# Two-layer block step: modulated attention, then gated bidirectional linear recurrence

A Trainium2 kernel in Tile, and a series of changes to it. Each change is traced through the code, then its result is given.

The kernel normalises and modulates five 128-token tiles, runs an attention layer of 16 query heads over 4 key/value heads, then a gated recurrent layer, and writes outputs, cache rows and final states. The projections read their activations from SBUF as the pair `hi` and `lo`, most of their weights stream through the four `raw` slots of `rawp` into the `wh`/`wl` ring, and `mm3` sums three PE products per block in PSUM. While the attention projections run, `background` advances the generator `gemv`, which computes the second layer's shift and scale, mostly on the vector engine. Attention is a software pipeline over `items`: at index n, `step_s` scores item n, `step_t` transposes item n - 3, `step_v` multiplies item n - 4 by the values (an item with m = 0 or 2 together with the one after it), and `step_q` loads and transposes later queries and keys. Dependences recorded on the tiles order the engines, and tiles of one tag take their slots in the order of their first writes.

## The inputs

The reference program's inputs, by name, type and shape:

~~~text
x_prompt: float32 [1, 128, 2048]
x_sample: float32 [1, 512, 2048]
c: float32 [1, 2048]
cache_k: float32 [1, 1, 256, 4, 128]
cache_v: float32 [1, 1, 256, 4, 128]
state_lru: float32 [1, 1, 2, 2048]
c_ctx: float32 [2048]
w_mod: float32 [2, 2048, 6144]
b_mod: float32 [2, 6144]
g_pre: float32 [2, 2048]
g_post: float32 [2, 2048]
w_in_attn: float32 [1, 2048, 5120]
q_norm: float32 [1, 128]
k_norm: float32 [1, 128]
w_out_attn: float32 [1, 2048, 2048]
w_in_lru: float32 [1, 2048, 4096]
conv_w: float32 [1, 4, 2048]
conv_b: float32 [1, 2048]
w_rg_a: float32 [1, 2, 8, 256, 256]
b_rg_a: float32 [1, 2, 2048]
w_rg_x: float32 [1, 2, 8, 256, 256]
b_rg_x: float32 [1, 2, 2048]
lru_lambda: float32 [1, 2, 2048]
w_out_lru: float32 [1, 2048, 2048]
~~~

## The kernel

This version passes the check below.

~~~python
import math
from contextlib import ExitStack
import concourse.bass as bass
import concourse.tile as tile
from concourse import mybir
from concourse.masks import make_identity
from concourse._compat import with_exitstack
F32 = mybir.dt.float32
F32R = mybir.dt.float32r
BF16 = mybir.dt.bfloat16
AF = mybir.ActivationFunctionType
ALU = mybir.AluOpType
AX = mybir.AxisListType
PSUM = bass.MemoryType.PSUM
D = 2048
KT = 16
NL = 512
NP = 128
TW = 644
TH = TW // 2
PO = 514
TE = PO + NP
TOFF = [0, 128, 256, 384, PO]
PAIRS = [(0, 1), (2, 3), (4,)]
NH = 16
NKV = 4
HD = 128
EPS = 1e-6
QSCALE = HD ** -0.5
NORM = "dadad"
AHEAD = 3
QV = (1, 2, 3)
QO = (2, 2, 3)
PB = 4
GATE2 = (1, 2, 5)
GATE1 = (3, 4, 5, 6)
NB1 = 2
LAST = [[(0, 1)], [(2, 3), (4,)]]
@with_exitstack
def hybrid_step(ctx: ExitStack, tc: tile.TileContext, i, o):
    nc = tc.nc
    V, S, G, PE, SY = nc.vector, nc.scalar, nc.gpsimd, nc.tensor, nc.sync
    mult, add, sub = ALU.mult, ALU.add, ALU.subtract
    def pool(name, bufs, space=None, stack=None):
        kw = {} if space is None else {"space": space}
        return (stack or ctx).enter_context(
            tc.tile_pool(name=name, bufs=bufs, reuse_waits="tile", **kw))
    cst = pool("cst", 1)
    actp = pool("actp", 1)
    rawp = pool("rawp", 4)
    ring = pool("ring", 3)
    small = pool("small", 2)
    pss = ExitStack()
    ps = pool("psA", 2, PSUM, stack=pss)
    psG = pool("psG", 1, PSUM, stack=pss)
    g_s = [tc.dram_tile([128, TW], F32, name=f"g_s{h}") for h in range(NH)]
    q_s = tc.dram_tile([NL + NP, D], F32, name="q_s")
    k_s = tc.dram_tile([NL + NP, 512], F32, name="k_s")
    v_s = tc.dram_tile([NL + NP, 512], F32, name="v_s")
    x1_s = [tc.dram_tile([128, D], F32, name=f"x1_s{m}") for m in range(5)]
    y_s = [tc.dram_tile([128, TW], F32, name=f"y_s{k}") for k in range(KT)]
    def ps1():
        return ps.tile([128, 512], F32, name="p1", tag="p1")
    def psd():
        return ps.tile([128, 2, 512], F32, name="pd", tag="pd")
    hi = actp.tile([128, KT, TW], F32R, name="hi")
    lo = actp.tile([128, KT, TW], F32R, name="lo")
    for t in (hi, lo):
        for a, b in ((NL, PO), (TE, TW)):
            G.memset(t[:, :, a:b].bitcast(F32), 0.0)
    ident = cst.tile([128, 128], F32, name="ident")
    make_identity(nc, ident)
    ones = cst.tile([128, 128], F32R, name="ones")
    V.memset(ones.bitcast(F32), 1.0)
    sel = cst.tile([128, 2, 2], F32R, name="sel")
    V.memset(sel.bitcast(F32), 0.0)
    for c in range(2):
        V.memset(sel[:, c, c:c + 1].bitcast(F32), 1.0)
    sel4 = cst.tile([128, 2], F32, name="sel4")
    V.tensor_reduce(sel4, ident.rearrange("p (j q) -> p q j", q=32)[:, :2], axis=AX.X, op=add)
    def load_cols(name, parts, n_cols=128):
        rows = cst.tile([128, 128], F32, name="vr", tag="vr", bufs=2)
        r = 0
        for ap in parts:
            n = ap.shape[0]
            SY.dma_start(rows[r:r + n], ap)
            r += n
        p = ps1()
        PE.transpose(p[:, :r], rows[:r], ident[:r, :r])
        t = cst.tile([128, n_cols], F32, name=name)
        V.tensor_copy(t[:, :r], p[:, :r])
        return t
    def fold(ap):
        return ap.rearrange("(a f) -> a f", f=128)
    def fold2(ap):
        return ap.rearrange("l (a f) -> (l a) f", f=128)
    VD = load_cols("VD", [fold(i["c"][0]), fold(i["c_ctx"])], 32)
    cT = cst.tile([128, KT, 2], F32, name="cT")
    sg = small.tile([128, 32], F32, name="sg", tag="sg")
    S.activation(sg, VD, AF.Sigmoid)
    V.tensor_tensor(cT.rearrange("p k c -> p c k"), VD.rearrange("p (c k) -> p c k", c=2),
                    sg.rearrange("p (c k) -> p c k", c=2), op=mult)
    ce = cst.tile([128, 32], F32, name="ce")
    ct = cst.tile([128, 32], F32, name="ct")
    def lam_setup():
        lam = VC[:, 64:96]
        n = small.tile([128, 32], F32, name="ln", tag="l0")
        e = small.tile([128, 32], F32, name="le", tag="l1")
        w = small.tile([128, 32], F32, name="lw", tag="l2")
        p = small.tile([128, 32], F32, name="lp", tag="l3")
        V.tensor_scalar(n, lam, -1.0, None, op0=mult)
        V.tensor_tensor(n, n, lam, op=ALU.max)
        S.activation(e, n, AF.Exp, scale=-1.0)
        V.tensor_scalar(w, e, 2.0, None, op0=add)
        V.reciprocal(w, w)
        V.tensor_tensor(w, w, e, op=mult)
        V.tensor_tensor(e, w, w, op=mult)
        V.tensor_scalar(p, e, 1.0 / 19, 1.0 / 17, op0=mult, op1=add)
        for j in (15, 13, 11, 9, 7, 5, 3, 1):
            V.tensor_tensor(p, p, e, op=mult)
            V.tensor_scalar(p, p, 1.0 / j, None, op0=add)
        V.tensor_tensor(p, p, w, op=mult)
        V.tensor_scalar(n, lam, 0.0, None, op0=ALU.min)
        V.scalar_tensor_tensor(n, p, -2.0, n, op0=mult, op1=add)
        V.tensor_scalar(ce, n, 8.0, None, op0=mult)
        V.tensor_scalar(ct, n, -4.0, None, op0=mult)
    def rstd_of(ss, n, count, tag):
        v = small.tile([128, n], F32, name="rv", tag=tag + "v")
        r = small.tile([128, n], F32, name="rr", tag=tag + "r")
        a = small.tile([128, n], F32, name="ra", tag=tag + "a")
        V.tensor_scalar(v, ss, 1.0 / count, EPS, op0=mult, op1=add)
        S.activation(a, v, AF.Sqrt)
        V.reciprocal(r, a)
        V.tensor_tensor(a, v, r, op=mult)
        V.tensor_tensor(a, a, r, op=mult)
        V.tensor_scalar(a, a, -0.5, 1.5, op0=mult, op1=add)
        V.tensor_tensor(r, r, a, op=mult)
        return r
    shift = [cst.tile([128, KT, 2], F32, name=f"shift{l}") for l in range(2)]
    scale = [cst.tile([128, KT, 2], F32, name=f"scale{l}") for l in range(2)]
    def load_w(w, row0, nk, col0, n):
        raw = rawp.tile([128, 2048], F32, name="raw", tag="raw")
        rows = w[row0:row0 + nk * 128, col0:col0 + n].rearrange("(k p) n -> p k n", p=128)
        SY.dma_start(raw[:, :nk * n].rearrange("p (k n) -> p k n", k=nk), rows)
        return raw
    def split_w(src):
        n = src.shape[1]
        wh = ring.tile([128, 1024], F32R, name="wh", tag="wh")[:, :n]
        wl = ring.tile([128, 1024], F32R, name="wl", tag="wl")[:, :n]
        with tc.high_priority():
            S.copy(wh, src)
            V.tensor_tensor(wl, src, wh.bitcast(F32), op=sub)
        return wh, wl
    def mm3(out, ah, al, bh, bl, first, last):
        PE.matmul(out, ah, bh, start=first, stop=False)
        PE.matmul(out, ah, bl, start=False, stop=False)
        PE.matmul(out, al, bh, start=False, stop=last)
    def gemm_nat(w, col0, after=None, pairs=PAIRS):
        acc = [psd() for _ in pairs]
        for kb in range(4):
            raw = load_w(w, kb * 512, 4, col0, 512)
            for half in range(2):
                wh, wl = split_w(raw[:, half * 1024:half * 1024 + 1024])
                for (a, ms), k2 in [(x, y) for x in zip(acc, pairs) for y in range(2)]:
                    k = kb * 4 + half * 2 + k2
                    bh, bl = wh[:, k2 * 512:k2 * 512 + 512], wl[:, k2 * 512:k2 * 512 + 512]
                    for j, m in enumerate(ms):
                        mm3(a[:, j], hi[:, k, TOFF[m]:TOFF[m] + 128], lo[:, k, TOFF[m]:TOFF[m] + 128],
                            bh, bl, k == 0, k == KT - 1)
            if after:
                after()
        return acc
    def gemm_T_cols(outs, w, col0, t, after, first):
        for kb in range(2):
            raw = load_w(w, kb * 1024, 8, col0, 256)
            for half in range(2):
                wh, wl = split_w(raw[:, half * 1024:half * 1024 + 1024])
                for f in range(2):
                    for k4 in range(4):
                        k = kb * 8 + half * 4 + k4
                        c = slice(k4 * 256 + f * 128, k4 * 256 + f * 128 + 128)
                        PE.matmul(outs[f], wh[:, c], hi[:, k, t], start=(k == 0 and first[f]), stop=False,
                                  skip_group_check=True)
                        PE.matmul(outs[f], wh[:, c], lo[:, k, t], start=False, stop=False, skip_group_check=True)
                        PE.matmul(outs[f], wl[:, c], hi[:, k, t], start=False, stop=(k == KT - 1),
                                  skip_group_check=True)
            after()
    def gemm_T_part(acc, raw, k0):
        for half in range(2):
            wh, wl = split_w(raw[:, half * 1024:half * 1024 + 1024])
            for f in range(2):
                a = acc[f]
                for k4 in range(4):
                    k = k0 + half * 4 + k4
                    c = slice(k4 * 256 + f * 128, k4 * 256 + f * 128 + 128)
                    for h in range(2):
                        t = slice(h * TH, h * TH + TH)
                        mm3(a[:, h, :TH], wh[:, c], wl[:, c], hi[:, k, t], lo[:, k, t], k == 0, k == KT - 1)
    def gemm_T(w, col0, after=None):
        acc = [psd(), psd()]
        for kb in range(2):
            gemm_T_part(acc, load_w(w, kb * 1024, 8, col0, 256), kb * 8)
            if after:
                after()
        return acc
    w_in = i["w_in_attn"][0]
    xs = ExitStack()
    pa = pool("pa", 1, stack=xs)
    def x_rows(m):
        return i["x_sample"][0, m * 128:m * 128 + 128] if m < 4 else i["x_prompt"][0]
    xn = [pa.tile([128, D], F32, name=f"xn{m}") for m in range(5)]
    c32 = pa.tile([128, KT, 32], F32, name="c32")
    G.memset(c32, 0.0)
    G.tensor_copy(c32[:, :, :2], cT)
    vacc = [psG.tile([128, len(ms), 512], F32, name=f"pg{j}", tag=f"pg{j}") for j, ms in enumerate(PAIRS)]
    def load_x(m):
        ssx = small.tile([128, 1], F32, name="ssx", tag="ssx")
        junk = pa.tile([128, D], BF16, name="junk", tag="junk")
        S.activation(junk, xn[m], AF.Square, accum_out=ssx)
        rx = rstd_of(ssx, 1, D, "rx")
        V.tensor_scalar(xn[m], xn[m], rx, None, op0=mult)
    def gemv0(fb, kb, pm):
        raw = rawp.tile([128, 2048], F32, name="raw", tag="raw")
        r4 = raw.rearrange("p (k a n) -> p k a n", k=4, a=2)
        for a in range(2):
            SY.dma_start(r4[:, :, a], i["w_mod"][0, kb * 512:kb * 512 + 512,
                                                 a * D + fb * 256:a * D + fb * 256 + 256]
                         .rearrange("(k p) n -> p k n", p=128))
        for j in range(4):
            PE.matmul(pm[32 * j:32 * j + 32], c32[:, kb * 4 + j], raw[:, j * 512:j * 512 + 512],
                      start=(kb == 0), stop=(kb == 3))
    def row0(pm):
        row = pa.tile([128, 512], F32, name="row", tag="row", bufs=1)
        S.copy(row, pm)
        return row
    def cols0(fb, pm, row):
        pc = pm[:, :8]
        for b in range(4):
            PE.matmul(pc[:, 2 * b:2 * b + 2], row[:, b * 128:b * 128 + 128], sel4, start=True, stop=True)
        kt = fb * 2
        tmp = small.tile([128, 2, 2, 2], F32, name="mt", tag="mt")
        bm = VA[:, 32:64].rearrange("p (a k) -> p a k", a=2)[:, :, kt:kt + 2]
        V.tensor_tensor(tmp, pc.rearrange("p (a f c) -> p a f c", a=2, f=2),
                        bm.unsqueeze(3).to_broadcast([128, 2, 2, 2]), op=add)
        V.scalar_tensor_tensor(scale[0][:, kt:kt + 2], tmp[:, 1], 1.0,
                               VA[:, kt:kt + 2].unsqueeze(2).to_broadcast([128, 2, 2]), op0=add, op1=mult)
        V.tensor_copy(shift[0][:, kt:kt + 2], tmp[:, 0])
    def put(k, c, src, t):
        sc, sh = scale[0][:, k, c:c + 1], shift[0][:, k, c:c + 1]
        n = t.stop - t.start
        v = pa.tile([128, NL], F32, name="v", tag="v", bufs=2)
        S.activation(hi[:, k, t], src, AF.Identity, scale=sc, bias=sh)
        S.activation(v[:, :n], src, AF.Identity, scale=sc, bias=sh)
        V.tensor_tensor(lo[:, k, t], v[:, :n], hi[:, k, t].bitcast(F32), op=sub)
    def x_t(k):
        p = ps1()
        for m in range(4):
            PE.transpose(p[:, m * 128:m * 128 + 128], xn[m][:, k * 128:k * 128 + 128], ident)
        return p
    def load_wv(fb):
        w = pa.tile([128, 1024], F32, name="wv", tag="wv", bufs=2)
        SY.dma_start(w.rearrange("p (k n) -> p k n", k=2),
                     w_in[fb * 256:fb * 256 + 256, 2560:3072].rearrange("(k p) n -> p k n", p=128))
        return w
    def v_part(fb, k2, toks, w):
        k = fb * 2 + k2
        for m in toks:
            t = slice(TOFF[m], TOFF[m] + 128)
            b = slice(k2 * 512, k2 * 512 + 512)
            mm3(vacc[m // 2][:, m % 2], hi[:, k, t], lo[:, k, t], w[0][:, b], w[1][:, b], k == 0, k == KT - 1)
    VA = load_cols("VA", [fold2(i["g_pre"]), fold2(i["b_mod"])])
    with tc.manual_schedule():
        for m in range(5):
            SY.dma_start(xn[m], x_rows(m))
        for m in range(5):
            load_x(m)
        wv = None
        for n in range(9):
            now = n < 8
            if now:
                pm = ps.tile([128, 512], F32, name="pm", tag="pm", bufs=1)
                gemv0(n, 0, pm)
                wn = load_wv(n)
            if n:
                v_part(n - 1, 0, (0, 1), wv)
            if now:
                gemv0(n, 1, pm)
            if n:
                v_part(n - 1, 0, (2, 3), wv)
            if now:
                gemv0(n, 2, pm)
            if n:
                v_part(n - 1, 0, (4,), wv)
            if now:
                xt = [x_t(n * 2 + f) for f in range(2)]
                wn = split_w(wn)
                gemv0(n, 3, pm)
                row = row0(pm)
            if n:
                v_part(n - 1, 1, (0, 1), wv)
            if now:
                cols0(n, pm, row)
            if n:
                v_part(n - 1, 1, (2, 3, 4), wv)
            if now:
                for f in range(2):
                    put(n * 2 + f, 0, xt[f], slice(0, NL))
                p = ps1()
                for f in range(2):
                    PE.transpose(p[:, f * 128:f * 128 + 128], xn[4][:, (n * 2 + f) * 128:(n * 2 + f) * 128 + 128],
                                 ident)
                for f in range(2):
                    put(n * 2 + f, 1, p[:, f * 128:f * 128 + 128], slice(PO, TE))
                wv = wn
    VB = load_cols("VB", [fold2(i["conv_w"][0]), fold(i["conv_b"][0])], 80)
    VC = load_cols("VC", [fold2(i["b_rg_a"][0]), fold2(i["b_rg_x"][0]), fold2(i["lru_lambda"][0]),
                          fold2(i["state_lru"][0, 0])])
    xs.close()
    xs = ExitStack()
    pb = pool("pb", 1, stack=xs)
    def gemv():
        for part in range(2):
            for half in range(2):
                acc = [pb.tile([128, 1024], F32, name=f"ga{c}", tag=f"ga{c}") for c in range(2)]
                for kb in range(8):
                    w = rawp.tile([128, 2048], F32, name="raw", tag="raw")
                    w2 = w.rearrange("p (k n) -> p k n", k=2)
                    SY.dma_start(w2, i["w_mod"][1, kb * 256:kb * 256 + 256,
                                                part * D + half * 1024:part * D + half * 1024 + 1024]
                                 .rearrange("(k p) n -> p k n", p=128))
                    for k2 in range(2):
                        k = kb * 2 + k2
                        for c in range(2):
                            if k == 0:
                                V.tensor_scalar(acc[c], w2[:, k2], cT[:, k, c:c + 1], None, op0=mult)
                            else:
                                V.scalar_tensor_tensor(acc[c], w2[:, k2], cT[:, k, c:c + 1], acc[c],
                                                       op0=mult, op1=add)
                    yield
                pd_ = psd()
                for c in range(2):
                    ah, al = split_w(acc[c])
                    for j, x in enumerate((ah, al)):
                        for b in range(2):
                            PE.matmul(pd_[:2, b], sel[:, c], x[:, b * 512:b * 512 + 512], start=(c + j == 0),
                                      stop=(c + j == 2))
                row = pb.tile([2, 2, 512], F32, name="row", tag="row")
                S.copy(row, pd_[:2])
                for k in range(8):
                    PE.transpose(pd_[:, 0, 2 * k:2 * k + 2], row[:, k // 4, (k % 4) * 128:(k % 4) * 128 + 128],
                                 ident[:2, :2])
                kt = half * 8
                src = pd_[:, 0, :16].rearrange("p (k c) -> p c k", c=2)
                bcol = VA[:, 80 + part * 16 + kt:80 + part * 16 + kt + 8].unsqueeze(1).to_broadcast([128, 2, 8])
                if part == 0:
                    V.tensor_tensor(shift[1][:, kt:kt + 8].rearrange("p k c -> p c k"), src, bcol, op=add)
                else:
                    tmp = small.tile([128, 2, 8], F32, name="gt", tag="gt")
                    V.tensor_tensor(tmp, src, bcol, op=add)
                    gp = VA[:, 16 + kt:16 + kt + 8].unsqueeze(1).to_broadcast([128, 2, 8])
                    V.scalar_tensor_tensor(scale[1][:, kt:kt + 8].rearrange("p k c -> p c k"), tmp, 1.0,
                                           gp, op0=add, op1=mult)
    gv = gemv()
    credit = [0.0]
    def background():
        credit[0] += 32 / 36
        while credit[0] >= 1:
            credit[0] -= 1
            next(gv, None)
    tab = {}
    for nm in ("rope_cos", "rope_sin"):
        t = pb.tile([128, 4, 128], F32, name=nm)
        SY.dma_start(t, i[nm].rearrange("(m p) d -> p m d", p=128))
        tab[nm] = t
    gains, ropeC, ropeS = {}, {}, {}
    for nm in ("q", "k"):
        g = pb.tile([128, 128], F32, name=f"gain_{nm}")
        src = i[nm + "_norm"]
        SY.dma_start(g, src[0:1, :].to_broadcast([128, 128]))
        if nm == "q":
            V.tensor_scalar(g, g, QSCALE, None, op0=mult)
        gains[nm] = g
        C = pb.tile([128, 4, 128], F32, name=f"ropeC_{nm}")
        V.tensor_tensor(C, tab["rope_cos"], g.unsqueeze(1).to_broadcast([128, 4, 128]), op=mult)
        Sn = pb.tile([128, 4, 2, 2, 32], F32, name=f"ropeS_{nm}")
        s5 = tab["rope_sin"].rearrange("p m (a h e) -> p m a h e", a=2, h=2)
        g4 = g.rearrange("p (a h e) -> p a h e", a=2, h=2)
        for m in range(4):
            for h in range(2):
                V.tensor_tensor(Sn[:, m, :, h], s5[:, m, :, h], g4[:, :, 1 - h], op=mult)
        ropeC[nm], ropeS[nm] = C, Sn
    def norm_rope(acc, nm, dst, extra=None):
        for a, ms in zip(acc, PAIRS):
            n = len(ms)
            qf = pb.tile([128, 2, 512], F32, name="qf", tag="qf", bufs=2)
            qs = pb.tile([128, 2, 512], F32, name="qs", tag="qs", bufs=2)
            S.copy(qf[:, :n], a[:, :n])
            S.activation(qs[:, :n], a[:, :n], AF.Square)
            ss = small.tile([128, 8], F32, name="ss", tag="ss")
            nh = n * 4
            V.tensor_reduce(ss[:, :nh], qs[:, :n].rearrange("p m (h d) -> p (m h) d", d=128), axis=AX.X, op=add)
            r = rstd_of(ss[:, :nh], nh, HD, f"rq{n}")
            qv = qf[:, :n].rearrange("p m (h d) -> p (m h) d", d=128)
            V.tensor_tensor(qv, qv, r.unsqueeze(2).to_broadcast([128, nh, 128]), op=mult)
            if ms[0] < 4:
                t2 = pb.tile([128, 2, 512], F32, name="t2", tag="t2")
                for j, m in enumerate(ms):
                    q3 = qf[:, j].rearrange("p (h d) -> p h d", d=128)
                    V.tensor_tensor(qs[:, j].rearrange("p (h d) -> p h d", d=128), q3,
                                    ropeC[nm][:, m].unsqueeze(1).to_broadcast([128, 4, 128]), op=mult)
                    q5 = qf[:, j].rearrange("p (h a f e) -> p h a f e", h=4, a=2, f=2)
                    t5 = t2[:, j].rearrange("p (h a f e) -> p h a f e", h=4, a=2, f=2)
                    for f in range(2):
                        V.tensor_tensor(t5[:, :, :, f], q5[:, :, :, 1 - f],
                                        ropeS[nm][:, m, :, f].unsqueeze(1).to_broadcast([128, 4, 2, 32]), op=mult)
                V.tensor_tensor(qs, qs, t2, op=add)
            else:
                V.tensor_tensor(qs[:, 0].rearrange("p (h d) -> p h d", d=128),
                                qf[:, 0].rearrange("p (h d) -> p h d", d=128),
                                gains[nm].unsqueeze(1).to_broadcast([128, 4, 128]), op=mult)
                if extra is not None:
                    G.dma_start(extra, qs[:, 0])
            G.dma_start(dst[ms[0] * 128:ms[0] * 128 + n * 128].rearrange("(m p) n -> p m n", p=128), qs[:, :n])
    def g_evac(acc, gb):
        for f in range(2):
            th = pb.tile([128, 2, 512], F32, name="qs", tag="qs", bufs=2)
            gg = pb.tile([128, 2, 512], F32, name="qf", tag="qf", bufs=2)
            S.activation(th[:, :, :TH], acc[f][:, :, :TH], AF.Tanh, scale=0.5)
            V.scalar_tensor_tensor(gg[:, :, :TH], th[:, :, :TH], 1.0, acc[f][:, :, :TH], op0=add, op1=mult)
            G.dma_start(g_s[gb * 2 + f].rearrange("p (h t) -> p h t", h=2), gg[:, :, :TH])
    for a, ms in zip(vacc, PAIRS):
        n = len(ms)
        vf = pb.tile([128, 2, 512], F32, name="qf", tag="qf", bufs=2)
        (V.tensor_copy if ms[0] == 2 else S.copy)(vf[:, :n], a[:, :n])
        G.dma_start(v_s[ms[0] * 128:ms[0] * 128 + n * 128].rearrange("(m p) n -> p m n", p=128), vf[:, :n])
        if ms[0] == 4:
            G.dma_start(o["new_cache_v"], vf[:, 0])
    pss.close()
    ps = pool("ps", 4, PSUM, stack=pss)
    norm_rope(gemm_nat(w_in, 2048, background), "k", k_s, o["new_cache_k"])
    for n in range(4):
        norm_rope(gemm_nat(w_in, n * 512, background), "q", q_s[:, n * 512:n * 512 + 512])
    for gb in range(8):
        g_evac(gemm_T(w_in, 3072 + gb * 256, background), gb)
    for _ in gv:
        pass
    lam_setup()
    xs.close()
    pss.close()
    xs = ExitStack()
    pc_ = pool("pc", 1, stack=xs)
    psS = pool("psS", 2, PSUM, stack=xs)
    psH = pool("psH", 4, PSUM, stack=xs)
    def pst():
        return psS.tile([128, 2, 512], F32, name="sp", tag="sp")
    def psh():
        return psH.tile([128, 512], F32, name="ph", tag="ph")
    def attn_kv(j):
        c = slice(j * 128, j * 128 + 128)
        raw = rawp.tile([128, 2048], F32, name="raw", tag="raw")
        kx = raw[:, :896].rearrange("p (t d) -> p t d", d=128)
        vx = pc_.tile([128, 7, 128], F32, name="vx", tag="vx")
        for x, cache, scr in ((kx, "cache_k", k_s), (vx, "cache_v", v_s)):
            SY.dma_start(x[:, 0:2], i[cache][0, 0, :, j, :].rearrange("(t p) d -> p t d", p=128))
            SY.dma_start(x[:, 2:7], scr[:, c].rearrange("(t p) d -> p t d", p=128))
        kh = pc_.tile([128, 896], F32R, name="kh", tag="kh", bufs=2)
        kl = pc_.tile([128, 896], F32R, name="kl", tag="kl", bufs=2)
        for a, e in ((0, 4), (4, 7)):
            p = psh()
            n = (e - a) * 128
            for t in range(a, e):
                PE.transpose(p[:, (t - a) * 128:(t - a) * 128 + 128], kx[:, t], ident)
            d = slice(a * 128, e * 128)
            S.copy(kh[:, d], p[:, :n])
            V.tensor_tensor(kl[:, d], p[:, :n], kh[:, d].bitcast(F32), op=sub)
        return kh, kl, vx
    def attn_v(j):
        kh, kl, vx = kvs[j]
        vh = pc_.tile([128, 7, 128], F32R, name="vh", tag="vh")
        vl = pc_.tile([128, 7, 128], F32R, name="vl", tag="vl")
        S.copy(vh, vx)
        G.tensor_tensor(vl, vx, vh.bitcast(F32), op=sub)
        vs[j] = (vh, vl)
    def attn_q(h):
        raw = rawp.tile([128, 2048], F32, name="raw", tag="raw")
        qx = raw[:, :640].rearrange("p (t d) -> p t d", t=5)
        SY.dma_start(qx, q_s[:, h * 128:h * 128 + 128].rearrange("(t p) d -> p t d", p=128))
        gt = raw[:, 640:640 + TW]
        SY.dma_start(gt, g_s[h])
        qh = ring.tile([128, 1024], F32R, name="wh", tag="wh")
        ql = ring.tile([128, 1024], F32R, name="wl", tag="wl")
        qs_[h] = qh, ql, gt, raw[:, 640 + TW:640 + TW + 512], qx
    def attn_qt(h, a, e):
        qh, ql, _, _, qx = qs_[h]
        p = psh()
        for m in range(a, e):
            PE.transpose(p[:, (m - a) * 128:(m - a) * 128 + 128], qx[:, m], ident)
        d = slice(a * 128, e * 128)
        n = (e - a) * 128
        S.copy(qh[:, d], p[:, :n])
        V.tensor_tensor(ql[:, d], p[:, :n], qh[:, d].bitcast(F32), op=sub)
    def softmax(sv, n, P, eng):
        mx = small.tile([128, 2], F32, name="mx", tag="mx", bufs=4)
        sm = small.tile([128, 2], F32, name="sm", tag="sm", bufs=4)
        rs = small.tile([128, 2], F32, name="rs", tag="rs", bufs=4)
        V.tensor_reduce(mx[:, :n], sv, axis=AX.XY if n == 1 else AX.X, op=ALU.max, negate=True)
        for j in range(n):
            src, dst = (sv, P) if n == 1 else (sv[:, j], P[:, j])
            S.activation(dst, src, AF.Exp, bias=mx[:, j:j + 1], accum_out=sm[:, j:j + 1])
        V.reciprocal(rs[:, :n], sm[:, :n])
        for j in range(n):
            dst = P if n == 1 else P[:, j]
            if eng == "a":
                S.activation(dst, dst, AF.Copy, scale=rs[:, j:j + 1])
            elif eng == "p":
                G.tensor_scalar(dst, dst, rs[:, j:j + 1], None, op0=mult)
            else:
                V.tensor_scalar(dst, dst, rs[:, j:j + 1], None, op0=mult)
    kvs, vs, qs_, live = {}, {}, {}, {}
    def stage_s(it):
        h, m = it
        j = h // 4
        kh, kl = kvs[j][:2]
        qh, ql = qs_[h][:2]
        sp = pst()
        P = pc_.tile([128, 2, 384], F32, name="P", tag="P", bufs=PB)
        live[it] = P
        if m < 4:
            t = slice(m * 128, m * 128 + 128)
            for b in range(2):
                ks = slice(b * 384, b * 384 + 384)
                mm3(sp[:, b, :384], qh[:, t], ql[:, t], kh[:, ks], kl[:, ks], True, True)
            softmax(sp[:, :, :384], 1, P, NORM[m])
        else:
            for e in range(2):
                qh, ql = qs_[h - 1 + e][:2]
                mm3(sp[:, e, :128], qh[:, 512:640], ql[:, 512:640], kh[:, 768:896], kl[:, 768:896], True, True)
            softmax(sp[:, :, :128], 2, P[:, :, :128], NORM[4])
    pts = {}
    def stage_t(it):
        h, m = it
        P = live.pop(it)
        if m in (0, 2, 4):
            pts["h"] = pc_.tile([128, 6, 256], F32R, name="pth", tag="pth", bufs=2)
            pts["l"] = pc_.tile([128, 6, 256], F32R, name="ptl", tag="ptl", bufs=2)
        pth, ptl = pts["h"], pts["l"]
        if m < 4:
            qc = slice((m % 2) * 128, (m % 2) * 128 + 128)
            for b in range(2):
                pt = psh()
                for c in range(3):
                    PE.transpose(pt[:, c * 128:c * 128 + 128], P[:, b, c * 128:c * 128 + 128], ident)
                src = pt[:, :384].rearrange("p (c q) -> p c q", q=128)
                dh, dl = pth[:, b * 3:b * 3 + 3, qc], ptl[:, b * 3:b * 3 + 3, qc]
                S.copy(dh, src)
                V.tensor_tensor(dl, src, dh.bitcast(F32), op=sub)
        else:
            pt = psh()
            for e in range(2):
                PE.transpose(pt[:, e * 128:e * 128 + 128], P[:, e, :128], ident)
            S.copy(pth[:, 0], pt[:, :256])
            V.tensor_tensor(ptl[:, 0], pt[:, :256], pth[:, 0].bitcast(F32), op=sub)
        return pth, ptl
    pos = {}
    def stage_v(it, pth, ptl):
        h, m = it
        vh, vl = vs[h // 4]
        if m in (0, 2):
            return
        if m in (1, 4):
            pos[h] = psh()
        po = pos[h]
        if m < 4:
            c = (m // 2) * 256
            for kt in range(6):
                mm3(po[:, c:c + 256], vh[:, kt], vl[:, kt], pth[:, kt], ptl[:, kt], kt == 0, kt == 5)
        else:
            mm3(po[:, :256], vh[:, 6], vl[:, 6], pth[:, 0], ptl[:, 0], True, True)
        if m < 3:
            return
        yv = qs_[h][3]
        if m == 3:
            V.scalar_tensor_tensor(yv, po, 0.5, qs_[h][2][:, :512], op0=mult, op1=mult)
            S.copy(hi[:, h, :512], yv)
            G.tensor_tensor(lo[:, h, :512], yv, hi[:, h, :512].bitcast(F32), op=sub)
        else:
            h0 = h - 1
            for e in range(2):
                V.scalar_tensor_tensor(yv[:, e * 128:e * 128 + 128], po[:, e * 128:e * 128 + 128], 0.5,
                                       qs_[h0 + e][2][:, PO:TE], op0=mult, op1=mult)
            y2 = yv[:, :256].rearrange("p (h t) -> p h t", h=2)
            S.copy(hi[:, h0:h0 + 2, PO:TE], y2)
            V.tensor_tensor(lo[:, h0:h0 + 2, PO:TE], y2, hi[:, h0:h0 + 2, PO:TE].bitcast(F32), op=sub)
    items = []
    for h in range(NH):
        items += [(h, m) for m in range(4)]
        if h % 2:
            items.append((h, 4))
    done = {}
    kvs[0] = attn_kv(0)
    attn_q(0)
    attn_qt(0, 0, 4)
    attn_qt(0, 4, 5)
    def step_s(n):
        if n < len(items):
            stage_s(items[n])
    def step_t(n):
        if 0 <= n - AHEAD < len(items):
            done[n - AHEAD] = stage_t(items[n - AHEAD])
    def step_v(n):
        a = n - AHEAD - 1
        if 0 <= a < len(items):
            h, m = items[a]
            if m == 0 and h % 4 == 0:
                attn_v(h // 4)
            stage_v((h, m), *done.pop(a))
    def step_q(n):
        if n >= len(items):
            return
        h, m = items[n]
        nxt = h + 1
        if nxt < NH:
            if m == 3 and h % 4 == 3:
                kvs[nxt // 4] = attn_kv(nxt // 4)
            q0, q1, q2 = QO if h % 2 else QV
            if m == q0:
                attn_q(nxt)
            if m == q1:
                attn_qt(nxt, 0, 4)
            if m == q2:
                attn_qt(nxt, 4, 5)
    for n in range(len(items) + AHEAD + 1):
        for f in (step_s, step_t, step_v, step_q):
            f(n)
    xs.close()
    ps = pool("ps2", 4, PSUM)
    gpool = pool("gpool", 1)
    def gate_cols(l, ps_, Gs):
        for n in range(4):
            c0 = 2 * D + n * 512
            acc = gpool.tile([128, 2, 512], F32, name="ga", tag="ga")
            gp = gpool.tile([128, 512], F32, name="gp", tag="gp")
            SY.dma_start(gp, i["g_post"][l:l + 1, n * 512:n * 512 + 512].to_broadcast([128, 512]))
            G.memset(acc, 0.0)
            for c in range(2):
                SY.dma_start(acc[0:1, c], i["b_mod"][l:l + 1, c0:c0 + 512])
            for kb in range(4):
                raw = load_w(i["w_mod"][l], kb * 512, 4, c0, 512)
                for k4 in range(4):
                    for c in range(2):
                        V.scalar_tensor_tensor(acc[:, c], raw[:, k4 * 512:k4 * 512 + 512],
                                               cT[:, kb * 4 + k4, c:c + 1], acc[:, c], op0=mult, op1=add)
                yield
            Gc = ps_[0].tile([128, 2, 512], F32, name="Gc", tag="Gc", bufs=2)
            pg = psd()
            ah, al = split_w(acc.rearrange("p c n -> p (c n)"))
            for c in range(2):
                PE.matmul(pg[:, c], ones, ah[:, c * 512:c * 512 + 512], start=True, stop=False)
                PE.matmul(pg[:, c], ones, al[:, c * 512:c * 512 + 512], start=False, stop=True)
            V.tensor_tensor(Gc, pg, gp.unsqueeze(1).to_broadcast([128, 2, 512]), op=mult)
            Gs.append(Gc)
    def drain(g):
        for _ in g:
            pass
    def out_proj(w, p, gc, Gs, finish, late=None, double=()):
        oG = p.tile([128, 5, D], F32, name="oG")
        ss = p.tile([128, 5, 4], F32, name="sso")
        rest = iter(())
        kb = [0]
        def after():
            kb[0] += 1
            for _ in range(2 if kb[0] in double else 1):
                next(gc, None)
            next(rest, None)
            if late:
                late(kb[0])
        for n in range(4):
            cs = slice(n * 512, n * 512 + 512)
            for grp in ([PAIRS] if n < 3 else LAST):
                acc = gemm_nat(w, n * 512, after, pairs=grp)
                drain(rest)
                Gc = Gs[n]
                for a, ms in zip(acc, grp):
                    k, c = len(ms), ms[0] // 4
                    V.tensor_tensor(oG[:, ms[0]:ms[0] + k, cs], a[:, :k],
                                    Gc[:, c].unsqueeze(1).to_broadcast([128, k, 512]), op=mult)
                    for j, m in enumerate(ms):
                        S.activation(a[:, j], a[:, j], AF.Square, accum_out=ss[:, m, n:n + 1])
                if n == 3:
                    rest = finish(grp, oG, ss)
        return rest
    def post_rstd(ms, ss):
        k = len(ms)
        st = small.tile([128, 2], F32, name="sst", tag="sst")
        V.tensor_reduce(st[:, :k], ss[:, ms[0]:ms[0] + k], axis=AX.X, op=add)
        return rstd_of(st[:, :k], k, D, f"ro{k}")
    def x1_tile(m, oG, r, j, src):
        raw = rawp.tile([128, 2048], F32, name="raw", tag="raw")
        SY.dma_start(raw, src)
        V.scalar_tensor_tensor(raw, oG[:, m], r[:, j:j + 1], raw, op0=mult, op1=add)
        return raw
    xs = ExitStack()
    pd = pool("pd", 1, stack=xs)
    def finish0(grp, oG, ss):
        rs = [post_rstd(ms, ss) for ms in grp]
        for ms, r in zip(grp, rs):
            for j, m in enumerate(ms):
                xt = x1_tile(m, oG, r, j, x_rows(m))
                G.dma_start(x1_s[m], xt)
                sx = small.tile([128, 1], F32, name="sx", tag="sx")
                S.activation(oG[:, m], xt, AF.Square, accum_out=sx)
                r1 = rstd_of(sx, 1, D, "r1")
                V.tensor_scalar(oG[:, m], xt, r1, None, op0=mult)
                if m:
                    yield
        for ms in grp:
            n, c, t0 = len(ms), ms[0] // 4, TOFF[ms[0]]
            nk = 8 // n
            t = slice(t0, t0 + n * 128)
            for kb in range(KT // nk):
                p = psd()
                pv = p.rearrange("p b n -> p (b n)").rearrange("p (k j t) -> p k j t", k=nk, j=n)
                for k in range(nk):
                    kk = kb * nk + k
                    for j, m in enumerate(ms):
                        PE.transpose(pv[:, k, j], oG[:, m, kk * 128:kk * 128 + 128], ident)
                v = pd.tile([128, 8, 128], F32, name="v", tag="v", bufs=2)
                vv = v.rearrange("p (k j) t -> p k j t", k=nk)
                for k in range(nk):
                    kk = kb * nk + k
                    sc, sh = scale[1][:, kk, c:c + 1], shift[1][:, kk, c:c + 1]
                    if k * n * 2 >= 8:
                        S.activation(vv[:, k], pv[:, k], AF.Identity, scale=sc, bias=sh)
                    else:
                        V.tensor_scalar(vv[:, k], pv[:, k], sc, sh, op0=mult, op1=add)
                ks = slice(kb * nk, kb * nk + nk)
                v3 = v.rearrange("p (k j) t -> p k (j t)", k=nk)
                S.copy(hi[:, ks, t], v3)
                V.tensor_tensor(lo[:, ks, t], v3, hi[:, ks, t].bitcast(F32), op=sub)
                if kb % 2:
                    yield
    gates = [], []
    gc0 = gate_cols(0, [pd], gates[0])
    rest = out_proj(i["w_out_attn"][0], pd, gc0, gates[0], finish0, double=GATE2)
    w_l = i["w_in_lru"][0]
    p0s = []
    for blk in range(NB1):
        p0 = psd()
        p0s.append(p0)
        for e in range(2):
            gemm_T_cols([p0[:, e, 0:256], p0[:, e, 256:512]], w_l, e * D + blk * 256, slice(0, 256),
                        lambda: next(rest, None), (True, False))
    drain(rest)
    xs.close()
    xs = ExitStack()
    pe = pool("pe", 1, stack=xs)
    st = cst.tile([128, 2, KT], F32, name="st")
    def pad():
        xp = pe.tile([128, TW + 4], F32, name="xp", tag="xp")
        G.memset(xp[:, 0:1], 0.0)
        G.memset(xp[:, TW + 1:], 0.0)
        return xp
    def conv(xp, kt):
        xc = pe.tile([128, TW], F32, name="xc", tag="xc", bufs=3)
        V.tensor_scalar(xc, xp[:, 0:TW], VB[:, kt:kt + 1], VB[:, 64 + kt:65 + kt], op0=mult, op1=add)
        for j in range(1, 4):
            V.scalar_tensor_tensor(xc, xp[:, j:j + TW], VB[:, j * 16 + kt:j * 16 + kt + 1], xc,
                                   op0=mult, op1=add)
        xh = pe.tile([128, TW], F32R, name="xh", tag="xh", bufs=2)
        xl = pe.tile([128, TW], F32R, name="xl", tag="xl", bufs=2)
        S.copy(xh, xc)
        V.tensor_tensor(xl, xc, xh.bitcast(F32), op=sub)
        return xc, xh, xl
    pfs = []
    gc1 = gate_cols(1, pfs, gates[1])
    for blk in range(8):
        if blk in GATE1:
            next(gc1)
        xcs, gbs = [], []
        if blk < NB1:
            p0 = p0s[blk]
            t2 = slice(256, TW)
            n2 = TW - 256
            px, pg = psd(), psd()
            gemm_T_cols([px[:, 0, :n2], px[:, 1, :n2]], w_l, blk * 256, t2, lambda: None, (True, True))
            for f in range(2):
                xp = pad()
                S.copy(xp[:, 1:257], p0[:, 0, f * 256:f * 256 + 256])
                S.copy(xp[:, 257:TW + 1], px[:, f, :n2])
                xcs.append(conv(xp, blk * 2 + f))
            gemm_T_cols([pg[:, 0, :n2], pg[:, 1, :n2]], w_l, D + blk * 256, t2, lambda: None, (True, True))
            for f in range(2):
                g = pe.tile([128, TW], F32, name="gb", tag="gb", bufs=3)
                for dst, src in ((g[:, :256], p0[:, 1, f * 256:f * 256 + 256]), (g[:, 256:], pg[:, f, :n2])):
                    S.activation(dst, src, AF.Tanh, scale=0.5)
                    V.scalar_tensor_tensor(dst, dst, 1.0, src, op0=add, op1=mult)
                gbs.append(g)
        else:
            acc = gemm_T(w_l, blk * 256)
            for f in range(2):
                xp = pad()
                S.copy(xp[:, 1:TW + 1].rearrange("p (h t) -> p h t", h=2), acc[f][:, :, :TH])
                xcs.append(conv(xp, blk * 2 + f))
            acc = gemm_T(w_l, D + blk * 256)
            for f in range(2):
                g = pe.tile([128, TW], F32, name="gb", tag="gb", bufs=3)
                g2 = g.rearrange("p (h t) -> p h t", h=2)
                S.activation(g2, acc[f][:, :, :TH], AF.Tanh, scale=0.5)
                V.scalar_tensor_tensor(g2, g2, 1.0, acc[f][:, :, :TH], op0=add, op1=mult)
                gbs.append(g)
        raw = rawp.tile([128, 2048], F32, name="raw", tag="raw")
        r4 = raw.rearrange("p (g d k n) -> p g d k n", g=2, d=2, k=2)
        for g, nm in enumerate(("w_rg_a", "w_rg_x")):
            for d in range(2):
                SY.dma_start(r4[:, g, d], i[nm][0, d, blk].rearrange("(k p) n -> p k n", p=128))
        wg = [split_w(raw[:, g * 1024:g * 1024 + 1024]) for g in range(2)]
        for f in range(2):
            ft = blk * 2 + f
            gt = [pe.tile([128, 2, TW], F32, name=n_, tag=n_, bufs=b_)
                  for n_, b_ in (("R", 2), ("I", 2))]
            for d in range(2):
                for g in range(2):
                    a = psd()
                    wh, wl = wg[g]
                    for k in range(2):
                        c0 = (d * 2 + k) * 256 + f * 128
                        for h in range(2):
                            t = slice(h * TH, h * TH + TH)
                            mm3(a[:, h, :TH], wh[:, c0:c0 + 128], wl[:, c0:c0 + 128],
                                xcs[k][1][:, t], xcs[k][2][:, t], k == 0, k == 1)
                    bc = 32 * g + d * 16 + ft
                    S.activation(gt[g][:, d].rearrange("p (h t) -> p h t", h=2), a[:, :, :TH], AF.Sigmoid,
                                 bias=VC[:, bc:bc + 1])
            R, I = gt
            T = pe.tile([128, 2, TW], F32, name="T", tag="T", bufs=1)
            for d in range(2):
                S.activation(T[:, d], R[:, d], AF.Tanh, scale=ct[:, d * 16 + ft:d * 16 + ft + 1])
            for d in range(2):
                S.activation(R[:, d], R[:, d], AF.Exp, scale=ce[:, d * 16 + ft:d * 16 + ft + 1])
            V.scalar_tensor_tensor(T, R, 1.0, T, op0=add, op1=mult)
            V.tensor_scalar(R, T, -1.0, 1.0, op0=mult, op1=add)
            G.memset(R[:, :, NL:PO], 0.0)
            V.scalar_tensor_tensor(T, T, -2.0, T, op0=add, op1=mult)
            S.activation(T, T, AF.Sqrt, scale=-1.0)
            V.tensor_tensor(I, I, xcs[f][0].unsqueeze(1).to_broadcast([128, 2, TW]), op=mult)
            V.tensor_tensor(I, I, T, op=mult)
            G.memset(I[:, :, NL:PO], 0.0)
            G.tensor_copy(I[:, 1, NL:NL + 1], VC[:, 96 + 16 + ft:97 + 16 + ft])
            V.tensor_tensor_scan(T[:, 0, :TE], R[:, 0, :TE], I[:, 0, :TE], VC[:, 96 + ft:97 + ft], op0=mult, op1=add)
            V.tensor_tensor_scan(T[:, 1, :TE][:, ::-1], R[:, 1, :TE][:, ::-1], I[:, 1, :TE][:, ::-1], 0.0,
                                 op0=mult, op1=add)
            G.tensor_copy(st[:, 0, ft:ft + 1], T[:, 0, TE - 1:TE])
            G.tensor_copy(st[:, 1, ft:ft + 1], T[:, 1, PO:PO + 1])
            V.tensor_tensor(R[:, 0, :TE], T[:, 0, :TE], T[:, 1, :TE], op=add)
            V.scalar_tensor_tensor(R[:, 0, :TE], R[:, 0, :TE], 0.5, gbs[f][:, :TE], op0=mult, op1=mult)
            G.dma_start(y_s[ft][:, :TE], R[:, 0, :TE])
    xs.close()
    def final_state():
        p = psd()
        PE.transpose(p[:32, 0, :128], st.rearrange("p d k -> p (d k)"), ident)
        row = small.tile([32, 128], F32, name="grow", tag="grow")
        S.copy(row, p[:32, 0, :128])
        G.dma_start(o["new_state_lru"], row)
    def load_y(k):
        raw = rawp.tile([128, 2048], F32, name="raw", tag="raw")
        for e in range(2):
            r = raw[:, e * TE:e * TE + TE]
            SY.dma_start(r, y_s[k + e][:, :TE])
            S.copy(hi[:, k + e, :TE], r)
            V.tensor_tensor(lo[:, k + e, :TE], r, hi[:, k + e, :TE].bitcast(F32), op=sub)
    for k in range(0, KT - 2, 2):
        load_y(k)
    pf = pool("pf", 1)
    pfs.append(pf)
    def finish1(grp, oG, ss):
        rs = [post_rstd(ms, ss) for ms in grp]
        for ms, r in zip(grp, rs):
            for j, m in enumerate(ms):
                raw = rawp.tile([128, 2048], F32, name="raw", tag="raw")
                SY.dma_start(raw, x1_s[m])
                dst = o["y_sample"][m * 128:m * 128 + 128] if m < 4 else o["y_prompt"]
                nh = 2 if m >= 2 else 1
                for h in range(nh):
                    c = slice(h * D // nh, (h + 1) * D // nh)
                    V.scalar_tensor_tensor(raw[:, c], oG[:, m, c], r[:, j:j + 1], raw[:, c], op0=mult, op1=add)
                    (SY if m >= 2 else G).dma_start(dst[:, c], raw[:, c])
        yield
    def late(kb):
        if kb == 2:
            load_y(KT - 2)
        if kb == 4:
            final_state()
    drain(out_proj(i["w_out_lru"][0], pf, gc1, gates[1], finish1, late))
_INS = ["x_prompt", "x_sample", "c", "cache_k", "cache_v", "state_lru", "c_ctx", "w_mod", "b_mod", "g_pre",
        "g_post", "w_in_attn", "q_norm", "k_norm", "w_out_attn", "w_in_lru", "conv_w", "conv_b", "w_rg_a",
        "b_rg_a", "w_rg_x", "b_rg_x", "lru_lambda", "w_out_lru"]
_OUTS = {"y_prompt": (NP, D), "y_sample": (NL, D), "new_cache_k": (NP, 512), "new_cache_v": (NP, 512),
         "new_state_lru": (32, 128)}
def _rope_tables():
    import numpy as np
    n = np.arange(NL)
    inv = (np.float32(10000.0) ** (-np.arange(0, 64, 2, dtype=np.float32) / np.float32(64))).astype(np.float32)
    ar = (n // 64).astype(np.float32)[:, None] * inv
    ac = (n % 64).astype(np.float32)[:, None] * inv
    ang = np.concatenate([ar, ar, ac, ac], axis=-1).astype(np.float32)
    sin = np.sin(ang)
    sin[:, 0:32] *= -1
    sin[:, 64:96] *= -1
    return np.cos(ang).astype(np.float32), sin.astype(np.float32)
def kernel(**inputs):
    import numpy as np
    import concourse.bacc as bacc
    from concourse.bass_utils import run_bass_kernel_spmd
    nc = bacc.Bacc("TRN2", target_bir_lowering=False, num_devices=1)
    arrays = {n: np.ascontiguousarray(inputs[n]) for n in _INS}
    arrays["rope_cos"], arrays["rope_sin"] = _rope_tables()
    ins = {n: nc.dram_tensor(n, a.shape, mybir.dt.from_np(a.dtype), kind="ExternalInput").ap()
           for n, a in arrays.items()}
    outs = {n: nc.dram_tensor(n, s, F32, kind="ExternalOutput").ap() for n, s in _OUTS.items()}
    with tile.TileContext(nc) as tc:
        hybrid_step(tc, ins, outs)
    r = run_bass_kernel_spmd(nc, [arrays], core_ids=[0]).results[0]
    return (r["y_prompt"].reshape(1, NP, D), r["y_sample"].reshape(1, NL, D),
            r["new_cache_k"].reshape(1, 1, NP, NKV, HD), r["new_cache_v"].reshape(1, 1, NP, NKV, HD),
            r["new_state_lru"].reshape(1, 1, 2, D))
~~~

## The check

Each version is built for the chip and then run in the instruction-level simulator with its race detector on. The run must end, and the outputs must be finite and agree with the reference within bounds. A version can fail by a data race (a PSUM bank conflict among them), a semaphore race, a deadlock, NaN or inf, wrong values, a read of memory that it has not written, or a refusal by the build. The simulator fills memory that was never written with NaN and refuses most reads of bytes that still belong to an earlier tile. Tile gives a tile its slot at its first write; tiles of one tag take their slots in the order in which the code first writes them, while other ready work may be reordered; a deadlock over slots is found when the kernel is built.

## Change 1, to the kernel above

~~~diff
--- before.py
+++ after.py
@@ -363,7 +363,7 @@
     gv = gemv()
     credit = [0.0]
     def background():
-        credit[0] += 32 / 36
+        credit[0] += 32 / 33
         while credit[0] >= 1:
             credit[0] -= 1
             next(gv, None)
@@ -423,11 +423,10 @@
             G.dma_start(dst[ms[0] * 128:ms[0] * 128 + n * 128].rearrange("(m p) n -> p m n", p=128), qs[:, :n])
     def g_evac(acc, gb):
         for f in range(2):
-            th = pb.tile([128, 2, 512], F32, name="qs", tag="qs", bufs=2)
-            gg = pb.tile([128, 2, 512], F32, name="qf", tag="qf", bufs=2)
-            S.activation(th[:, :, :TH], acc[f][:, :, :TH], AF.Tanh, scale=0.5)
-            V.scalar_tensor_tensor(gg[:, :, :TH], th[:, :, :TH], 1.0, acc[f][:, :, :TH], op0=add, op1=mult)
-            G.dma_start(g_s[gb * 2 + f].rearrange("p (h t) -> p h t", h=2), gg[:, :, :TH])
+            gg = rawp.tile([128, 2048], F32, name="raw", tag="raw")[:, :TW].rearrange("p (h t) -> p h t", h=2)
+            S.activation(gg, acc[f][:, :, :TH], AF.Tanh, scale=0.5)
+            V.scalar_tensor_tensor(gg, gg, 1.0, acc[f][:, :, :TH], op0=add, op1=mult)
+            G.dma_start(g_s[gb * 2 + f].rearrange("p (h t) -> p h t", h=2), gg)
     for a, ms in zip(vacc, PAIRS):
         n = len(ms)
         vf = pb.tile([128, 2, 512], F32, name="qf", tag="qf", bufs=2)
@@ -459,7 +458,7 @@
         c = slice(j * 128, j * 128 + 128)
         raw = rawp.tile([128, 2048], F32, name="raw", tag="raw")
         kx = raw[:, :896].rearrange("p (t d) -> p t d", d=128)
-        vx = pc_.tile([128, 7, 128], F32, name="vx", tag="vx")
+        vx = raw[:, 896:1792].rearrange("p (t d) -> p t d", d=128)
         for x, cache, scr in ((kx, "cache_k", k_s), (vx, "cache_v", v_s)):
             SY.dma_start(x[:, 0:2], i[cache][0, 0, :, j, :].rearrange("(t p) d -> p t d", p=128))
             SY.dma_start(x[:, 2:7], scr[:, c].rearrange("(t p) d -> p t d", p=128))
~~~

The change speeds up `background`'s credit to `32 / 33`, makes `g_evac` compute in place in a `raw` tile instead of `qs` and `qf`, and puts every `vx` in the `raw` tile of its `kx`. Two things are to be checked: whether each `attn_q` gets a `raw` slot without waiting on work ordered behind its own `attn_qt`, and whether `g_evac`'s `raw` tiles take slots in an order that `load_w` can satisfy.

`items` puts (3,3) at 16, (3,4) at 17 and (4,0) at 18. In attention the four `raw` slots go, in order, to `attn_kv(0)`, `attn_q` of heads 0 to 4, `attn_kv(1)` at n = 16 and `attn_q` of head 5 at n = 19. Before that last load, heads 2 and 3 keep two slots until `stage_v` of (3,4), at n = 21, reads both `gt` views and head 3's `yv`. Head 4 keeps the third until (5,4). The `vx` view keeps the tile of `attn_kv(1)` until `attn_v(1)`, whose `vh` has one slot, held by group 0 until that same `stage_v` of (3,4).

Head 5 therefore waits on `stage_v` of (3,4). Its `po` is a `ph` tile first written at n = 21, behind the `ph` tile of `attn_qt(nxt, 0, 4)` at n = 20, which transposes the `qx` head 5 has not loaded. The circle is closed with four of four slots held.

In `g_evac`, each `gg` needs its finished `acc[f]` and a slot freed by earlier code, and is released by its own `G.dma_start`, ahead of the next `load_w`. That order can be satisfied; the attention order cannot.

Verdict: it deadlocks.

Result: the version deadlocked.

~~~text
DeadlockException: Deadlock detected!
Tile raw_5848 (needed by I-5849, InstDMACopy from kernel.py::486) is waiting for a slot of tag 'raw' (without tag= or offset=, a tile's tag is its name) of pool 'rawp' (bufs=4); all of that tag's slots are held by raw_5290, raw_5460, raw_5658, raw_5720.
Tile vh_5971 (needed by I-5973, InstTensorCopy from kernel.py::480) is waiting for a slot of tag 'vh' (without tag= or offset=, a tile's tag is its name) of pool 'pc' (bufs=1); all of that tag's slots are held by vh_5211.
If the tiles on a line above must be live at the same time, raise bufs= for their tag or give some of them another tag.
  line 919, in kernel: with tile.TileContext(nc) as tc:
~~~

## Change 2, to the kernel above

~~~diff
--- before.py
+++ after.py
@@ -459,7 +459,10 @@
         c = slice(j * 128, j * 128 + 128)
         raw = rawp.tile([128, 2048], F32, name="raw", tag="raw")
         kx = raw[:, :896].rearrange("p (t d) -> p t d", d=128)
-        vx = pc_.tile([128, 7, 128], F32, name="vx", tag="vx")
+        if j == 0:
+            vx = raw[:, 896:1792].rearrange("p (t d) -> p t d", d=128)
+        else:
+            vx = pc_.tile([128, 7, 128], F32, name="vx", tag="vx")
         for x, cache, scr in ((kx, "cache_k", k_s), (vx, "cache_v", v_s)):
             SY.dma_start(x[:, 0:2], i[cache][0, 0, :, j, :].rearrange("(t p) d -> p t d", p=128))
             SY.dma_start(x[:, 2:7], scr[:, c].rearrange("(t p) d -> p t d", p=128))
~~~

For `j == 0` the change places `vx` in columns 896 to 1791 of the `raw` tile that holds `kx`, and the other groups keep the `pc_` tile. Two things are to be checked: whether the four `raw` slots cover that tile and the `attn_q` tiles written until `attn_v(0)` has read `vx`, and whether `vx` of group 1 gets its `pc_` slot in time for `attn_v(1)`.

Both views have 7 × 128 = 896 columns, so `kx` ends at 895 and `vx` at 1791 of 2048. The first four attention tiles of `raw` are `attn_kv(0)` and `attn_q` of heads 0, 1 (n = 1) and 2 (n = 6). The fifth, head 3, is written at n = 10. `attn_v(0)` runs in `step_v` at n = 4, when no `vh` exists yet, and its `S.copy(vh, vx)` and `G.tensor_tensor` are the last reads of `vx`. Head 3 thus finds that slot released by earlier code. Head 4 at n = 15 and `attn_kv(1)` at n = 16 take the slots of heads 0 and 1, freed by `stage_v` of (1,4) at n = 12.

From group 1 on, the `raw` tile of `attn_kv` carries only `kx`, freed by the transposes inside `attn_kv`, so head 5 takes that slot at n = 19. The single `pc_` slot of `vx` has no holder before n = 16. `attn_v(1)` at n = 22 follows `stage_v` of (3,4) at n = 21, which frees `vh`. Groups 2 and 3 write `vx` at n = 34 and 52, after `attn_v` at n = 22 and 40.

Verdict: it passes the check.

Result: the version passed the check.

## Change 3, to the kernel above

~~~diff
--- before.py
+++ after.py
@@ -52,7 +52,7 @@
     small = pool("small", 2)
     pss = ExitStack()
     ps = pool("psA", 2, PSUM, stack=pss)
-    psG = pool("psG", 1, PSUM, stack=pss)
+    psG = pool("psG", 2, PSUM, stack=pss)
     g_s = [tc.dram_tile([128, TW], F32, name=f"g_s{h}") for h in range(NH)]
     q_s = tc.dram_tile([NL + NP, D], F32, name="q_s")
     k_s = tc.dram_tile([NL + NP, 512], F32, name="k_s")
~~~

The change raises the buffer count of the PSUM pool `psG`, which holds the `vacc` tiles, from one to two. Two things are to be checked: whether the slots of `psG` under the tags `pg0`, `pg1` and `pg2` fit in the eight PSUM banks beside `p1` and `pm` of `psA`, and whether each `vacc` tile keeps one slot from its first `v_part` until its copy into `vf`.

While `psG` is open, `psA` serves two tags. `p1` is `[128, 512]` in F32, 2048 bytes per partition, with two buffers, and `pm` has the same size with `bufs=1`. The Trainium skill's page "PSUM — Partial Sum Buffer" gives 2 KiB per bank and eight banks, so `psA` takes three and five remain. `psd` is not called until `ps` has been rebound after `pss.close()`, so the tag `pd` adds nothing here.

The `vacc` tiles follow `PAIRS`: `pg0` and `pg1` are `[128, 2, 512]`, two banks each, and `pg2` is `[128, 1, 512]`, one bank. One buffer per tag is 2 + 2 + 1 = 5 banks. Each tag has its own slots, so a count of two asks for 10 banks, and 3 + 10 = 13 exceeds eight.

Each tag is used once, by the list that builds `vacc`. Its tile is accumulated by `v_part` from n = 1 to n = 8 and copied into `vf` before `pss.close()`, so it keeps one slot throughout. That place holds, but the second slot per tag is reserved all the same, and the pool cannot be placed.

Verdict: the build refuses it.

Result: the version was refused by the build.

~~~text
ValueError: Not enough space for pool "psG" with 20 kb per partition, max_allocated=0 in MemoryType.PSUM. There was 5 banks left
  Pool allocated at kernel.py:46
  line 921, in kernel: hybrid_step(tc, ins, outs)
~~~

## Change 4, to the kernel above

~~~diff
--- before.py
+++ after.py
@@ -459,7 +459,7 @@
         c = slice(j * 128, j * 128 + 128)
         raw = rawp.tile([128, 2048], F32, name="raw", tag="raw")
         kx = raw[:, :896].rearrange("p (t d) -> p t d", d=128)
-        vx = pc_.tile([128, 7, 128], F32, name="vx", tag="vx")
+        vx = raw[:, 896:1792].rearrange("p (t d) -> p t d", d=128)
         for x, cache, scr in ((kx, "cache_k", k_s), (vx, "cache_v", v_s)):
             SY.dma_start(x[:, 0:2], i[cache][0, 0, :, j, :].rearrange("(t p) d -> p t d", p=128))
             SY.dma_start(x[:, 2:7], scr[:, c].rearrange("(t p) d -> p t d", p=128))
~~~

The change places `vx` of every key/value group in columns 896 to 1791 of the `raw` tile that holds `kx`, in place of a `pc_` tile. Two things are to be checked: whether both `vx` loads stay inside `raw` and clear of `kx`, and whether every `attn_q` after a later `attn_kv` gets a `raw` slot without waiting on an `attn_v` or `stage_v` ordered behind its own `attn_qt`.

The two loads of `vx` fill tiles 0 to 1 and 2 to 6 of a 7 × 128 view, columns 896 to 1791. `kx` ends at 895 and `raw` has 2048 columns, so neither load leaves the tile or touches `kx`.

`attn_kv(1)` runs at n = 16, item (3,3), and `attn_q` of head 5 at n = 19, item (4,1). Heads 0 and 1 are finished at n = 12, so the four slots are then held by heads 2, 3, 4 and `attn_kv(1)`. Heads 2 and 3 release theirs when `stage_v` of (3,4), at n = 21, has read both `gt` views and head 3's `yv`; head 4 does so only at (5,4). The fourth waits for `attn_v(1)` to read `vx`, but `vh` has one slot, and group 0 keeps it until `stage_v` of (3,4) has used `vh[:, 6]`.

That `stage_v` needs a `ph` tile for `po`, first written at n = 21. The `ph` tile of `attn_qt(nxt, 0, 4)` for head 5 comes earlier, at n = 20, and its transposes read the `qx` still waiting for a `raw` slot. Load, transpose, `po` and release wait on each other in a ring.

Verdict: it deadlocks.

Result: the version deadlocked.

~~~text
DeadlockException: Deadlock detected!
Tile raw_5864 (needed by I-5865, InstDMACopy from kernel.py::487) is waiting for a slot of tag 'raw' (without tag= or offset=, a tile's tag is its name) of pool 'rawp' (bufs=4); all of that tag's slots are held by raw_5306, raw_5476, raw_5674, raw_5736.
Tile vh_5987 (needed by I-5989, InstTensorCopy from kernel.py::481) is waiting for a slot of tag 'vh' (without tag= or offset=, a tile's tag is its name) of pool 'pc' (bufs=1); all of that tag's slots are held by vh_5227.
If the tiles on a line above must be live at the same time, raise bufs= for their tag or give some of them another tag.
  line 920, in kernel: with tile.TileContext(nc) as tc:
~~~

## Change 5, on top of change 2

~~~diff
--- before.py
+++ after.py
@@ -363,7 +363,7 @@
     gv = gemv()
     credit = [0.0]
     def background():
-        credit[0] += 32 / 36
+        credit[0] += 32 / 33
         while credit[0] >= 1:
             credit[0] -= 1
             next(gv, None)
~~~

The change raises the credit that each `background` call adds from `32 / 36` to `32 / 33`, so the steps of `gemv` are issued earlier among the projections. Two things are to be checked: whether the `pd` tile of each `gemv` tail gets a slot beside the accumulators of the surrounding `gemm_nat` or `gemm_T`, and whether the `raw` and `wh`/`wl` tiles can be released in the new interleaving.

`background` is called 36 times: four per `gemm_nat` over five projections, two per `gemm_T` over eight. `gemv` yields 32 times, and its tails run in steps 9, 17, 25 and 33. At 32/33 per call these steps fall in calls 10, 18, 26 and 35. Calls 10 and 18 lie in the `gemm_nat` of q blocks 1 and 3, where three accumulators are open and `pd_` is the fourth of four `pd` slots. The preceding accumulators were already read by a `norm_rope` written earlier. Calls 26 and 35 lie in the `gemm_T` of `gb` 2 and 7: two accumulators plus `pd_` make three. Each tail reads `pd_` out within its own step.

Each of the first 32 `gemv` steps writes one `raw` tile and reads it with four vector instructions before its `yield`. A `load_w` tile is freed by its two `split_w` calls, and the `wh`/`wl` tiles of a tail by matmuls into `pd_`. `ga0` and `ga1` are refilled only after those `split_w` calls. Every release thus precedes, in code, the write needing it. After step 33, `next(gv, None)` does nothing.

Verdict: it passes the check.

Result: the version passed the check.

## Change 6, on top of change 2

~~~diff
--- before.py
+++ after.py
@@ -423,11 +423,10 @@
             G.dma_start(dst[ms[0] * 128:ms[0] * 128 + n * 128].rearrange("(m p) n -> p m n", p=128), qs[:, :n])
     def g_evac(acc, gb):
         for f in range(2):
-            th = pb.tile([128, 2, 512], F32, name="qs", tag="qs", bufs=2)
-            gg = pb.tile([128, 2, 512], F32, name="qf", tag="qf", bufs=2)
-            S.activation(th[:, :, :TH], acc[f][:, :, :TH], AF.Tanh, scale=0.5)
-            V.scalar_tensor_tensor(gg[:, :, :TH], th[:, :, :TH], 1.0, acc[f][:, :, :TH], op0=add, op1=mult)
-            G.dma_start(g_s[gb * 2 + f].rearrange("p (h t) -> p h t", h=2), gg[:, :, :TH])
+            gg = rawp.tile([128, 2048], F32, name="raw", tag="raw")[:, :TW].rearrange("p (h t) -> p h t", h=2)
+            S.activation(gg, acc[f][:, :, :TH], AF.Tanh, scale=0.5)
+            V.scalar_tensor_tensor(gg, gg, 1.0, acc[f][:, :, :TH], op0=add, op1=mult)
+            G.dma_start(g_s[gb * 2 + f].rearrange("p (h t) -> p h t", h=2), gg)
     for a, ms in zip(vacc, PAIRS):
         n = len(ms)
         vf = pb.tile([128, 2, 512], F32, name="qf", tag="qf", bufs=2)
~~~

The change makes `g_evac` write its tanh into a `raw` tile and finish the gate there in place, instead of using the `qs` and `qf` tiles. Two things are to be checked: whether the `raw` slots taken by `gg` are released without waiting on a `load_w` or `attn_kv` tile ordered behind them, and whether `V.scalar_tensor_tensor` reads each `gg` element before overwriting it and after `S.activation` wrote it.

Per `gb`, the `raw` tiles are two from `load_w`, at most one from `gemv` after each, then `gg` for f = 0 and 1. A `load_w` tile is released by its two `split_w` calls and a `gemv` tile by its vector reads, all written ahead of `g_evac`. `gg` is written once `acc[f]` is complete, and its last reader is its own `G.dma_start` into `g_s`. None of this touches a later tile, so the next `load_w`, or `attn_kv(0)` after `gb` 7, can follow. In attention `attn_kv(0)` and heads 0 to 2 fill four slots; head 3 at n = 10 comes after `attn_v(0)` at n = 4 has read `vx`.

`gg` covers 644 = 2 × 322 columns, the shape of `acc[f][:, :, :TH]`. The vector instruction depends on the activation through the tile and waits for it. It reads and writes `gg` through one identical pattern. The Trainium skill's page "VectorE: DVE Perf Modes" puts an fp32 instruction with a PSUM operand at 1×, one result per cycle, so each element is read before its result lands there. The product stays (tanh + 1) × `acc[f]`, and the DMA reads it afterwards.

Verdict: it passes the check.

Result: the version passed the check.

## Change 7, on top of change 6

~~~diff
--- before.py
+++ after.py
@@ -458,10 +458,7 @@
         c = slice(j * 128, j * 128 + 128)
         raw = rawp.tile([128, 2048], F32, name="raw", tag="raw")
         kx = raw[:, :896].rearrange("p (t d) -> p t d", d=128)
-        if j == 0:
-            vx = raw[:, 896:1792].rearrange("p (t d) -> p t d", d=128)
-        else:
-            vx = pc_.tile([128, 7, 128], F32, name="vx", tag="vx")
+        vx = pc_.tile([128, 7, 128], F32, name="vx", tag="vx")
         for x, cache, scr in ((kx, "cache_k", k_s), (vx, "cache_v", v_s)):
             SY.dma_start(x[:, 0:2], i[cache][0, 0, :, j, :].rearrange("(t p) d -> p t d", p=128))
             SY.dma_start(x[:, 2:7], scr[:, c].rearrange("(t p) d -> p t d", p=128))
~~~

The change removes the `j == 0` case from `attn_kv`, so every `vx` is a `pc_` tile again, while `g_evac` keeps its `raw` tiles. Two things are to be checked: whether the single `vx` slot is released by each `attn_v` without waiting on the next `attn_kv`, and whether the `raw` tiles of `g_evac`, `attn_kv(0)` and the first `attn_q` calls can take the four slots in order.

`pc_` gives `vx` one slot, and its readers are `S.copy(vh, vx)` and `G.tensor_tensor` in `attn_v`. `attn_kv` writes `vx` before the loop and at n = 16, 34 and 52, for items (3,3), (7,3) and (11,3). `attn_v` runs at n = 4, 22, 40 and 58, so each of the first three releases precedes the next write. `attn_v` also needs the single slots of `vh` and `vl`; `stage_v` of (3,4), (7,4) and (11,4) frees them at n = 21, 39 and 57, one index earlier. No `attn_v` needs a later `attn_kv`.

The last `gg` tiles, of `gb` 7, depend only on their `acc[f]` and are released by their own `G.dma_start`; any remaining `gemv` tile is released by its vector reads. `attn_kv(0)` then fills `raw` with `kx` alone, freed by the transposes into two `ph` tiles in the same call. Heads 0, 1 and 2 use three slots, and head 3 at n = 10 has the fourth. `stage_v` of (1,4) frees heads 0 and 1 at n = 12, ahead of head 4 at n = 15 and `attn_kv(1)` at n = 16. The `kx` transposes of `attn_kv(1)` free a slot for head 5 at n = 19.

Verdict: it passes the check.

Result: the version passed the check.
